# A change to a kernel

A Trainium2 kernel in raw Bass. Each change is traced through the code before it is run; then its result is given, and at the end why.

## The inputs

From the reference program:

~~~python
D_MODEL = 1024
BATCH = 1
SEQ = 512
DEPTH = 2
CHUNK = 64
D_CONV = D_MODEL // 4
CONV_WIDTH = 31
SB_HEAD_DIM = 64
D_SB = D_MODEL // 2
N_SB_HEADS = D_SB // SB_HEAD_DIM
RET_HEAD_DIM = 64
D_RET = D_MODEL // 4
N_RET_HEADS = D_RET // RET_HEAD_DIM
D_MIX = D_CONV + D_SB + D_RET
D_IN_PROJ = 2 * D_CONV + 3 * D_SB + 4 * D_RET
D_FF = ((8 * D_MODEL // 3 + 127) // 128) * 128
Q_BLOCK = 128
ROPE_BASE = 10000.0
EPS = 1e-6
DEPTH_2 = 1
MLA_WIDTH = D_MODEL // 2
MLA_V_DIM = 64
MLA_HEADS = MLA_WIDTH // MLA_V_DIM
MLA_QK_NOPE = 64
MLA_QK_ROPE = 32
MLA_Q_RANK = D_MODEL // 4
MLA_KV_RANK = D_MODEL // 8
ROPE_THETA = 10000.0
GDN_WIDTH = D_MODEL // 4
GDN_HEAD_DIM = 64
GDN_HEADS = GDN_WIDTH // GDN_HEAD_DIM
GDN_CONV = 4
POOL_WIDTH = D_MODEL - MLA_WIDTH - GDN_WIDTH
POOL_WINDOWS = (2, 4, 8, 16)
POOL_GROUPS = 4
POOL_GROUP_DIM = POOL_WIDTH // POOL_GROUPS
MIX_WIDTH = MLA_WIDTH + GDN_WIDTH + POOL_WIDTH
IN_PROJ_DIM = sum(IN_SIZES)
N_GROUPS = 4
EXPERTS_PER_GROUP = 8
def setup_inputs(seed=0):
    out = dict(first_inputs(seed))
    for name, value in second_inputs(seed + 1).items():
        if name != "x":
            out[name + "_2"] = value
    return out
def setup_inputs(seed=0):
    import zlib
    import numpy as np
    out = dict(_drawn_inputs(seed))
    spreads = {}
    factors = {'ffn1_norm': 2.707,
     'conv_ln_g': 4.112,
     'conv_ln_b': 4.161,
     'ret_norm_g': 4.755,
     'ffn2_norm': 3.888,
     'mla_q_norm_2': 8.0,
     'mla_kv_norm_2': 6.815,
     'gdn_out_norm_2': 17.42,
     'pool_scale_2': 9.701,
     'router_b_group_2': 26.716,
     'router_b_expert_2': 6.724}
    for name, (base, spread) in spreads.items():
        noise = np.random.default_rng([zlib.crc32(name.encode()), seed]).standard_normal(out[name].shape)
        drawn = base * np.exp(spread * noise) if base else spread * noise
        out[name] = __import__('jax').numpy.asarray(drawn.astype(out[name].dtype))
    for name, factor in factors.items():
        out[name] = (out[name] * factor).astype(out[name].dtype)
    return out
~~~

## The kernel

This version passes the check below. Parts that the changes do not touch are left out, as marked.

~~~python
from contextlib import ExitStack
import concourse.bass as bass
import numpy as np
from concourse import mybir
F32 = mybir.dt.float32
F32R = mybir.dt.float32r
U32 = mybir.dt.uint32
ACT = mybir.ActivationFunctionType
ALU = mybir.AluOpType
AXX = mybir.AxisListType.X
P = 128
T = 512
D = 1024
KD = D // P
NT = T // P
# ... lines 16 to 25 left out
HEAD = 64
# ... lines 27 to 29 left out
CONV_TAPS = 31
PAD = CONV_TAPS - 1
MLA_HEADS = 8
NOPE, ROPE = 64, 32
QK = NOPE + ROPE
# ... lines 35 to 38 left out
EXPERTS = 32
NBLOCK = EXPERTS + (2 * T - EXPERTS) // P
GROUPS = 4
PER_GROUP = EXPERTS // GROUPS
ALPHA = 2 ** 0.25
RMS_EPS, LN_EPS = 1e-6, 1e-5
BIG = 1e30
# ... lines 46 to 77 left out
    tt = np.arange(T)[None, :]
# ... lines 79 to 87 left out
    t["expert_id"] = np.tile(np.arange(EXPERTS)[None, :], (P, 1))
# ... lines 89 to 93 left out
    at, out = 0, {}
# ... lines 95 to 113 left out
ROW_AT, ROW_W = offsets([("dt_bias", GDN_HEADS), ("a_log", GDN_HEADS), ("router_b", GROUPS + EXPERTS)])
SCRATCH = {"h_rows": (T, D), "slot_token": (NBLOCK * P, 1), "block_rows": (NBLOCK * P, D)}
class Queue:
    def __init__(self, sem):
        self.sem, self.count, self.steps, self.reached = sem, 0, [], {}
    def wait(self, *marks):
        for sem, value in marks:
            if value > self.reached.get(id(sem), 0):
                self.reached[id(sem)] = value
                self.steps.append(lambda e, s=sem, v=value: e.wait_ge(s, v))
    def do(self, op, *marks):
        self.wait(*marks)
        self.count += 1
        self.steps.append(lambda e: op(e).then_inc(self.sem, 1))
        return self.sem, self.count
    def quiet(self, op, *marks):
        self.wait(*marks)
# ... lines 131 to 134 left out
class Buffer:
    def __init__(self, ap):
        self.ap, self.free = ap, ()
    def release(self, *marks):
        self.free = marks
class Rotation:
    def __init__(self, aps):
        self.buffers, self.n = [Buffer(a) for a in aps], 0
    def take(self):
        for _ in self.buffers:
            b = self.buffers[self.n % len(self.buffers)]
            self.n += 1
            if b.free is not None:
                break
        assert b.free is not None, "all taken, before their readers are queued"
        out = Buffer(b.ap)
        out.free, b.free = b.free, None
        out.release = lambda *marks, b=b: setattr_free(b, marks)
        return out
def setattr_free(b, marks):
    b.free = marks
def build(nc, io, stages=None):
    with ExitStack() as ctx:
# ... lines 158 to 164 left out
        rowp = sbuf("rowp", [1, ROW_W])
        small = sbuf("small", [P, 464])
# ... lines 167 to 169 left out
        V, A, PE, G = (Queue(sem(f"{n}_done")) for n in ("vector", "scalar", "tensor", "gpsimd"))
        S = Queue(sem("sync_unused"))
        slot_full = [sem(f"slot{i}_full") for i in range(NSLOT)]
        s_const, s_param, s_out = sem("common_tables_loaded"), sem("parameters_loaded"), sem("out_stored")
        s_tables = sem("tables_loaded")
        def tile(i, n=1):
            return arena[:, i * T:(i + n) * T]
        def K(name, a=0, b=None):
            group = next(g for g, (at_, _) in TABLE_AT.items() if name in at_)
            lo, hi = TABLE_AT[group][0][name]
            return tables[group][:, lo + a:(hi if b is None else lo + b)]
        def W(name, a=0, b=None):
            lo, hi = PARAM_AT[name]
            return param[:, lo + a:(hi if b is None else lo + b)]
        banks = Rotation([psum[:, i, :] for i in range(8)])
        arena, temps = None, None
        hid_hi = hid_lo = None
        phase, phases = [None], []
        def begin(name, tiles, temp_tiles, group=None, hidden=False):
# ... lines 189 to 198 left out
            arena = phase[0].enter_context(nc.sbuf_tensor(f"arena{n}", [P, tiles * T], F32))
            temps = Rotation([tile(i) for i in temp_tiles])
            if group:
                tables[group] = phase[0].enter_context(nc.sbuf_tensor(f"tables{n}", [P, TABLE_AT[group][1]], F32))
                dst = tables[group]
                G.steps.append(lambda e: e.dma_start(dst[:, :], io[group]).then_inc(s_tables, 16))
                loaded[0] += 16
        loaded = [0]
        def mm(out, lhsT, rhs, start, stop, *marks, last=False, loose=False):
            def op(e):
                return e.matmul(out, lhsT, rhs, start=start, stop=stop, skip_group_check=loose)
            return PE.do(op, *marks) if last else PE.quiet(op, *marks)
        holds_exp_ln = [False]
        def act(out, in_, func, *marks, scale=1.0, bias=0.0, accum=None):
            if func in (ACT.Exp, ACT.Ln) and not holds_exp_ln[0]:
                A.steps.append(lambda e: e.preload_act_table_set("natural_log_exp_and_others"))
                holds_exp_ln[0] = True
            elif func in (ACT.Silu, ACT.Sigmoid):
                holds_exp_ln[0] = False
            if accum is not None:
                return A.do(lambda e: e.activation(out, in_, func, bias=bias, scale=scale, accum_out=accum), *marks)
            return A.do(lambda e: e.activation(out, in_, func, bias=bias, scale=scale), *marks)
        def tt(out, a, b, op, *marks, q=V):
            return q.do(lambda e: e.tensor_tensor(out, a, b, op), *marks)
        def ts(out, a, s1, s2, op0, op1, *marks, q=V):
            if op1 is None:
                return q.do(lambda e: e.tensor_scalar(out, a, s1, None, op0), *marks)
            return q.do(lambda e: e.tensor_scalar(out, a, s1, s2, op0, op1), *marks)
        def stt(out, a, s, b, op0, op1, *marks):
            return V.do(lambda e: e.scalar_tensor_tensor(out=out, in0=a, scalar=s, in1=b, op0=op0, op1=op1), *marks)
        def copy(out, a, *marks, q=V):
            if q is A:
                return act(out, a, ACT.Copy, *marks)
            return q.do(lambda e: e.tensor_copy(out, a), *marks)
        def fence():
            marks = [q.last for q in (V, A, PE, G) if q.count]
            for q in (V, A, G):
                q.wait(*marks)
# ... lines 237 to 240 left out
        def load(src, width=SLOT):
# ... lines 242 to 245 left out
            S.wait(*slot_free[i])
            slot_free[i] = None
            S.steps.append(lambda e: e.dma_start(ring[:, i, 0:width], src).then_inc(slot_full[i], 16))
# ... lines 249 to 261 left out
            def __init__(self, items):
                self.items = list(items)[::-1]
                self.slot, self.raws, self.ready = None, [], []
# ... lines 265 to 283 left out
            def take(self):
                if not self.ready:
                    self.fill()
                got = self.ready.pop(0)
                self.fill()
                return got
# ... lines 290 to 312 left out
        def inv_root(out, ss, n, eps, *marks):
            m = act(out, ss, ACT.Ln, *marks, scale=1.0 / n, bias=K(eps)[0:out.shape[0]])
            return act(out, out, ACT.Exp, m, scale=-0.5)
# ... lines 316 to 323 left out
        A.steps.append(lambda e: e.dma_start(param[:, :], io["params"]).then_inc(s_param, 16))
        A.steps.append(lambda e: e.dma_start(tables["common"][:, :], io["common"]).then_inc(s_const, 16))
        A.steps.append(lambda e: e.dma_start(rowp[:, :], io["rows"]).then_inc(s_const, 16))
        for q in (V, A):
            q.wait((s_param, 16))
        class SquareSum:
            def __init__(self, n, stat="ones"):
                self.n, self.k, self.stat = n, 0, stat
                self.acc = temps.take() if n == 1 else sums.take()
                self.sum = self.acc.ap[:, 0:T]
            def add(self, src, *marks):
                self.k += 1
                if self.k == 1:
                    self.mark = act(self.sum, src, ACT.Square, *marks, *self.acc.free)
                    return
                buf = temps.take()
                m = act(buf.ap, src, ACT.Square, *marks, *buf.free)
                self.mark = tt(self.sum, self.sum, buf.ap, ALU.add, m, self.mark, q=G)
                buf.release(self.mark)
            def flush(self):
                assert self.k == self.n
                self.bank = banks.take()
                self.mark = mm(self.bank.ap, K(self.stat), self.sum, True, True, self.mark, *self.bank.free, last=True)
                self.acc.release(self.mark)
        class Normed:
            def __init__(self, gain, at):
                self.gain, self.at, self.stats, self.ready, self.r = gain, at, SquareSum(KD), [], None
            def add(self, d, *marks, h_read=()):
                t = temps.take()
                m = ts(t.ap, x[:, d, :], W(self.gain, self.at + d, self.at + d + 1), None, ALU.mult, None, *marks, *t.free)
                m = split(h_hi[:, d, :], h_lo[:, d, :], t.ap, m, *h_read, qlo=G)
                t.release(*m)
                self.ready.append(m)
# ... lines 357 to 381 left out
        def mod_columns():
# ... lines 383 to 385 left out
            for at, (j, acc, m) in enumerate(mod_waiting):
# ... lines 387 to 449 left out
        def mixer1(layer, h, r_tile, then):
# ... lines 451 to 459 left out
                def take(n, b, m):
                    mk = h.scaled(tile(dst + n), b.ap, m, scale=scale)
                    b.release(mk)
                    ready[dst + n] = mk
# ... lines 464 to 508 left out
            for q in (V, PE):
                q.wait((s_tables, loaded[0]))
            def rotate(dst):
                def take(n, b, m):
                    plain = temps.take()
                    mp = h.scaled(plain.ap, b.ap, m, *plain.free)
                    b.release(mp)
                    sw = banks.take()
                    ms = mm(sw.ap, K("swap64"), plain.ap, True, True, mp, *sw.free, last=True)
                    m1 = tt(tile(dst + n), plain.ap, K("cos64"), ALU.mult, mp)
                    turned = temps.take()
                    m2 = tt(turned.ap, sw.ap, K("sin64"), ALU.mult, ms, *turned.free)
                    sw.release(m2)
                    plain.release(m1, ms)
                    m3 = tt(tile(dst + n), tile(dst + n), turned.ap, ALU.add, m1, m2)
                    turned.release(m3)
                    ready[dst + n] = m3
# ... lines 526 to 534 left out
            def before_only(buf, queue_after):
                marks = []
                for kt in order:
                    blk = buf[:, part[kt][0]:part[kt][0] + P]
# ... lines 539 to 542 left out
            def sb_scores(i):
                rows = head_rows(i)
                q, k = tile(q_sb + i // 2), tile(k_sb + i // 2)
                bb = [banks.take() for _ in range(3)]
# ... lines 547 to 557 left out
                for bi, (a, b) in enumerate(spans):
                    ms = stt(sp.ap[:, a:b], bb[bi].ap[:, 0:b - a], 0.0, e.ap[:, a:b], ALU.max, ALU.add, me, *sp.free)
# ... lines 560 to 583 left out
            def conv_taps():
                for tap in range(CONV_TAPS):
                    for n in range(2):
                        at = (layer * 2 + n) * CONV_TAPS + tap
                        w = W("conv_w", at, at + 1)
                        src = vpad[:, n, tap:tap + T]
                        if tap == 0:
                            b0 = W("conv_b", layer * 2 + n, layer * 2 + n + 1)
# ... lines 592 to 600 left out
            def sb_mix(i, bb, sp, sp_ready, z_read):
                rows = head_rows(i)
                w = wts_.take()
                for kt in order:
# ... lines 605 to 610 left out
                    if kt == 0:
                        m_first = m
# ... lines 613 to 637 left out
            def ret_scores(i):
                rows = head_rows(i)
                out, s = [], softs.take()
                for kt in range(NT):
# ... lines 642 to 646 left out
                    ms = tt(s.ap[:, c:c + n], b.ap[:, 0:n], K(f"decay{i}", 0, n), ALU.mult, m, *s.free)
# ... lines 648 to 662 left out
            def conv_centre():
                mean = banks.take()
                for n in range(2):
                    m = mm(mean.ap, K("ones"), tile(acc + n), n == 0, n == 1, ready["conv", n], *mean.free, last=True)
                for n in range(2):
                    m1 = act(tile(k_sb + n), mean.ap, ACT.Copy, m, scale=-1.0 / 256)
                    m2 = tt(tile(acc + n), tile(acc + n), tile(k_sb + n), ALU.add, m1)
# ... lines 670 to 672 left out
            def conv_finish():
                var.flush()
                r = temps.take()
                mr = inv_root(r.ap, var.bank.ap, 256, "rms_eps", var.mark, *r.free)
                var.bank.release(mr)
                for n in range(2):
                    at = layer * 2 + n
# ... lines 680 to 692 left out
            var = SquareSum(2)
# ... lines 694 to 707 left out
            for n, (b, sv) in enumerate(pairs):
                sv.flush()
                r = temps.take()
                mr = inv_root(r.ap, sv.bank.ap, HEAD, "rms_eps", sv.mark, *r.free)
                sv.bank.release(mr)
                s = temps.take()
                ms = silu_of(s.ap, tile(g_r + n), ready[g_r + n], *s.free)
                m = tt(r.ap, b.ap, r.ap, ALU.mult, mr)
                b.release(m)
                at = layer * 2 + n
# ... lines 718 to 733 left out
        def mixer2(h_ready):
# ... lines 735 to 751 left out
                def take(n, b, m):
                    mk = copy(dst(n), b.ap, m, *m_pads, q=q)
                    b.release(mk)
                    ready[name, n] = mk
# ... lines 756 to 779 left out
            for q in (V, PE, G):
                q.wait((s_tables, loaded[0]))
# ... lines 782 to 795 left out
            def rotate(rows_ap, mp, *marks):
                sw = banks.take()
                r = slice(NOPE, QK)
                ms = mm(sw.ap[r, :], K("swap32")[r, NOPE:QK], rows_ap, True, True, mp, *sw.free, last=True)
                s = temps.take()
                m2 = tt(s.ap[r, :], sw.ap[r, :], K("sin32")[r, :], ALU.mult, ms, *s.free)
                sw.release(m2)
                m1 = tt(rows_ap, rows_ap, K("cos32")[r, :], ALU.mult, mp, ms)
                m3 = tt(rows_ap, rows_ap, s.ap[r, :], ALU.add, m1, m2)
# ... lines 805 to 808 left out
            for hd in range(MLA_HEADS):
# ... lines 810 to 814 left out
                m2 = copy(tile(kf + hd)[NOPE:QK, :], kr.ap[NOPE:QK, :], ready["kr"], q=G)
# ... lines 816 to 837 left out
            scale = QK ** -0.5
            mx, neg, rs = small[:, 96:128], small[:, 128:160], small[:, 160:192]
            def mla_scores(hd):
# ... lines 841 to 853 left out
                for b, p, n, c in out:
                    me = act(p, b.ap[:, 0:n], ACT.Exp, m, *whole.free, scale=scale, bias=neg[:, c:c + 1],
                             accum=rs[:, c:c + 1])
# ... lines 857 to 864 left out
            def mla_turn(whole, probs):
                bb, f = [banks.take() for _ in range(3)], flip.take()
# ... lines 867 to 891 left out
            def pool(g):
                src, m = ppad[:, g, :], ready["p", g]
                todo = [lo, hi]
                b = [sums.take(), sums.take()]
                rows = slice(0, P)
                for lvl in range(4):
# ... lines 898 to 901 left out
                    src = dst
                    if w in POOL_WINDOWS[2 * g:2 * g + 2]:
                        r_ = todo.pop(0)
# ... lines 905 to 924 left out
            def gdn_input(n):
# ... lines 926 to 928 left out
                for tap in range(GDN_TAPS):
                    w = W("gdn_conv", n * GDN_TAPS + tap, n * GDN_TAPS + tap + 1)
                    src = gpad[:, n, tap:tap + T]
# ... lines 932 to 953 left out
            def decay(hd):
# ... lines 955 to 986 left out
                for bank, rhs in ((ab_, tile(kb[f])), (qb_, qT(f))):
                    for t in range(NT):
                        sl = slice(t * P, (t + 1) * P)
                        mk = mm(bank.ap[:, sl], kT(f)[rows, sl], rhs[rows, sl], True, True, m_kb, unit[f], unit[2 + f],
                                *bank.free, last=True)
                for bank, dst, mask in ((ab_, AT + hd, "strict"), (qb_, QKT + hd, "incl")):
                    m3 = tt(tile(dst), bank.ap, dT.ap, ALU.mult, mk, m, scores_read)
# ... lines 994 to 1016 left out
            m2 = act(beta_c.rearrange("p (t n) -> p t n", t=NT), ab[:, :, 4:8], ACT.Exp, ready["ab"], scale=-1.0)
            m2 = ts(beta_c, beta_c, 1.0, None, ALU.add, None, m2)
            m2 = V.do(lambda e: e.reciprocal(beta_c, beta_c), m2)
# ... lines 1020 to 1085 left out
            for lv in range(6):
# ... lines 1087 to 1098 left out
                for hd in range(GDN_HEADS):
# ... lines 1100 to 1103 left out
                    for t in range(NT):
                        sl = slice(t * P, (t + 1) * P)
                        m = mm(b.ap[:, sl], B_[:, sl], K("ident") if lv == 0 else T_[:, sl], True, True, mb, *b.free,
                               *((t_ready[hd],) if lv else ()), last=True)
                    if lv == 0:
                        for t in range(NT):
                            sl = slice(t * P, (t + 1) * P)
# ... lines 1111 to 1117 left out
                    for t in range(NT):
                        sl = slice(t * P, (t + 1) * P)
# ... lines 1120 to 1156 left out
            for ch in range(T // CHUNK):
# ... lines 1158 to 1160 left out
                crow = slice(c0, c0 + CHUNK)
                csl = slice(ch * CHUNK, (ch + 1) * CHUNK)
                vbk = [banks.take(), banks.take()]
                for hd in range(GDN_HEADS):
                    f, par = hd // 2, hd % 2
                    rows = slice(HEAD * par, HEAD * par + HEAD)
# ... lines 1167 to 1172 left out
                for hd in range(GDN_HEADS):
                    f, par = hd // 2, hd % 2
                    rows = slice(HEAD * par, HEAD * par + HEAD)
# ... lines 1176 to 1178 left out
                for par in range(2):
                    u_ = uu.rearrange("p (t f q d) -> p t f q d", t=NT, f=2, q=2)[crow, t, :, par, :]
                    o_ = vn.rearrange("p (f q d) -> p f q d", f=2, q=2)[crow, :, par, :]
                    m_vn = tt(o_, u_, vbk[par].ap[crow, 0:2 * HEAD].rearrange("p (f d) -> p f d", f=2), ALU.subtract,
# ... lines 1183 to 1185 left out
                for hd in range(GDN_HEADS):
                    f, par = hd // 2, hd % 2
                    rows = slice(HEAD * par, HEAD * par + HEAD)
# ... lines 1189 to 1196 left out
                for hd in range(GDN_HEADS):
                    f, par = hd // 2, hd % 2
                    rows = slice(HEAD * par, HEAD * par + HEAD)
                    fs = slice(f * HEAD, (f + 1) * HEAD)
                    m_s.append(stt(after[rows, fs], state[rows, fs], tile(eB[f])[rows, (ch + 1) * CHUNK - 1:(ch + 1) * CHUNK],
                                   sbk[par].ap[rows, fs], ALU.mult, ALU.add, m, state_read))
                state_read = m_read
                for par in range(2):
                    sbk[par].release(m_s[-1])
                    rows = slice(HEAD * par, HEAD * par + HEAD)
                    m_o = copy(oT.rearrange("p (f n) -> p f n", f=2)[rows, :, csl],
                               obk[par].ap[rows, 0:2 * HEAD].rearrange("p (f d) -> p f d", f=2), mo, q=A)
                    obk[par].release(m_o)
            for f in range(2):
                s, r = gtemps_late[f]
                o_ = oT[:, f * T:(f + 1) * T]
                m = act(tile(s), o_, ACT.Square, m_o)
                b = banks.take()
                m = mm(b.ap, K("sum64"), tile(s), True, True, m, *b.free, last=True)
                m = inv_root(tile(r), b.ap, HEAD, "rms_eps", m)
                b.release(m)
                m = stt(o_, o_, W("gdn_g"), tile(r), ALU.mult, ALU.mult, m)
                m2 = silu_of(tile(s), tile(z_t + f), m)
                m = tt(o_, o_, tile(s), ALU.mult, m, m2)
                ready["y", 4 + f, 0] = ready["y", 4 + f, 1] = split(h_hi[:, 4 + f, :], h_lo[:, 4 + f, :], o_, m,
# ... lines 1222 to 1247 stand in the diff
            out = []
            for k in range(KD):
                t = Buffer(plain[:, k, :]) if plain is not None else temps.take()
                m = ts(t.ap, x[:, k, :], mod[:, sc + k:sc + k + 1], mod[:, sh + k:sh + k + 1], ALU.mult, ALU.add,
                       x_ready[k], *t.free)
                if plain is None:
                    m = split(h_hi[:, k, :], h_lo[:, k, :], t.ap, m, PE.last, qlo=G)
                    t.release(*m)
                out.append(m)
            return out
        def gated(d, src, which, m, release=None):
            gt = which * 3 * KD + 2 * KD + d
            s = temps.take()
            m = ts(s.ap, src, mod[:, gt:gt + 1], None, ALU.mult, None, m, *s.free)
            if release:
                release(m)
# ... lines 1264 to 1341 stand in the diff
                for u in range(t + 1):
                    mr = mm(o, K("before") if u == t else K("ones"), both[:, u * EXPERTS:(u + 1) * EXPERTS], u == 0,
                            u == t, m, *rank.free, last=True)
            count = banks.take()
# ... lines 1346 to 1351 stand in the diff
                m = tt(total, total, run, ALU.add, m)
            count.release(m)
            m = V.do(lambda e: e.tensor_tensor_scan(run, K("ones")[:, 0:EXPERTS], total, 0.0, ALU.mult, ALU.add), m)
# ... lines 1355 to 1382 stand in the diff
                    out=slots, out_offset=bass.IndirectOffsetOnAxis(ap=dest_u[:, c:c + 1], axis=0),
                    in_=K("token_id")[:, c // 2:c // 2 + 1], in_offset=None).then_inc(s_scatter, 16))
            G.wait((s_scatter, 16 * 2 * NT))
            tok_rows = at(16, P)
            G.steps.append(lambda e: e.dma_start(tok_rows[0:NBLOCK, :], slots.rearrange("(b p) o -> b (p o)", p=P)).then_inc(s_back, 16))
            b = banks.take()
            m = PE.do(lambda e: e.transpose(b.ap[:, 0:NBLOCK], tok_rows[0:NBLOCK, :], K("ident")[0:NBLOCK, 0:NBLOCK]),
                      (s_back, 16), *b.free)
            tok_u = small[:, 208:208 + NBLOCK].bitcast(U32)
            m_tok = copy(tok_u, b.ap[:, 0:NBLOCK], m)
            b.release(m_tok)
            NG = 3
            gathered = [at(17 + 2 * i, D) for i in range(NG)]
            s_gather = [sem(f"gathered{i}") for i in range(NG)]
            gather_free = [()] * NG
            turned = Rotation([at(23 + 2 * i, D) for i in range(2)])
            hid = Rotation([at(27, CW), arena[:, 27 * T + CW:28 * T]])
            hid_t = Rotation([at(28, CW), arena[:, 28 * T + CW:29 * T]])
            outs = Rotation([at(29 + 2 * i, D) for i in range(3)])
            s_y = [sem(f"block_rows_stored{i}") for i in range(3)]
            G.wait((s_rows, 16 * NT), m_tok)
            def gather(blk):
                i = blk % NG
                G.wait(*gather_free[i])
                G.steps.append(lambda e: e.indirect_dma_start(
                    out=gathered[i], out_offset=None, in_=io["h_rows"],
                    in_offset=bass.IndirectOffsetOnAxis(ap=tok_u[:, blk:blk + 1], axis=0)).then_inc(s_gather[i], 16))
                return i, (s_gather[i], 16 * (blk // NG + 1))
            def turn(blk, g):
# ... lines 1412 to 1414 left out
                for half in range(2):
                    b = banks.take()
                    for k in range(4):
                        m = PE.do(lambda e, o=b.ap[:, k * P:(k + 1) * P], s=gathered[i][:, (4 * half + k) * P:(4 * half + k + 1) * P]:
                                  e.transpose(o, s, K("ident")), full, *b.free)
                    mk = copy(x_t.ap[:, half * T:(half + 1) * T], b.ap, m, *x_t.free, q=(A, V)[half])
# ... lines 1421 to 1425 left out
            def expert_load(name, blk, half, marks=()):
                def src(e):
                    if blk not in expert_of:
                        expert_of[blk] = e.value_load(bexp_u[0:1, blk:blk + 1], min_val=0, max_val=EXPERTS - 1)
                    w = io[name][bass.DynSlice(expert_of[blk], 1)]
                    w = w.rearrange("a p c -> (a p) c")
                    return w if half is None else w[:, half * SLOT:(half + 1) * SLOT]
                return load_with(src)
# ... lines 1434 to 1436 left out
            def load_with(src):
                i, use = n_moe[0] % MOE_SLOTS, n_moe[0] // MOE_SLOTS + 1
                n_moe[0] += 1
                S.wait(*moe_free[i])
                moe_free[i] = None
                S.steps.append(lambda e: e.dma_start(moe_ring[:, i, :], src(e)).then_inc(moe_full[i], 16))
                return i, (moe_full[i], 16 * use)
            def gate_up(blk, x_t, x_marks):
                b = banks.take()
                for half in range(2):
                    i, full = expert_load("moe_in", blk, half)
# ... lines 1448 to 1466 left out
            def down(blk, ht, m_ht):
# ... lines 1468 to 1480 left out
                A.wait(*marks)
                A.steps.append(lambda e: e.dma_start(io["block_rows"][blk * P:(blk + 1) * P, :], ob.ap).then_inc(s_y[blk % 3], 16))
                ob.release((s_y[blk % 3], 16 * (blk // 3 + 1)))
            S.wait(*start, m_blk)
# ... lines 1485 to 1498 left out
            G.wait(*[(s_y[i], 16 * len(range(i, NBLOCK, 3))) for i in range(3)])
# ... lines 1500 to 1507 left out
            bb = [banks.take() for _ in range(KD)]
# ... lines 1509 to 1534 left out
        def run():
# ... lines 1536 to 1542 left out
            for q in (V, A, PE, G):
                q.wait((s_const, 32))
            for layer in range(DEPTH):
# ... lines 1546 to 1548 left out
                if layer == 0:
                    def aside():
                        if len(mod_waiting) == 4:
                            mod_columns()
                        mod_step(n_steps[0], c_ready)
                        n_steps[0] += 1
# ... lines 1555 to 1562 left out
                if layer == 0:
                    mod_columns()
                    for a in (KD, 4 * KD):
                        sl = mod[:, a:a + 2 * KD]
                        mod_marks.append(ts(sl, sl, 1.0, None, ALU.add, None, *mod_marks))
                if stage("ffn1"):
                    return
                begin("mixer1", 43, range(35, 42), "first")
# ... lines 1571 to 1574 left out
                for d in range(KD):
                    h.add(d, mixed_[d], h_read=(PE.last,))
# ... lines 1577 to 1582 left out
                    h = nxt
                else:
                    stats = SquareSum(KD)
                    ffn(h, tile(12), lambda d, m, h_read: stats.add(x[:, d, :], m))
                if stage("ffn2"):
                    return
            begin("mixer2", 43, range(40, 43), "second")
            stats.flush()
            r = temps.take()
            m = inv_root(r.ap, stats.bank.ap, D, "rms_eps", stats.mark, *r.free)
            stats.bank.release(m)
            xr = [stt(x[:, k, :], x[:, k, :], W("final_norm", k, k + 1), r.ap, ALU.mult, ALU.mult, m) for k in range(KD)]
            r.release(xr[-1])
            if stage("first"):
                return
            hr = modulate(xr, 0)
            y_ready = mixer2(hr)
            if stage("mixed"):
                fence()
                for k in range(KD):
# ... lines 1603 to 1614 stand in the diff
            phase[0].close()
            phase[0] = None
            split_ctx.close()
            begin("experts", 43, range(35, 43))
# ... lines 1619 to 1637 stand in the diff
            for s in S.steps:
                s(e)
        @block.scalar
        def _(e):
            for s in A.steps:
                s(e)
        @block.vector
        def _(e):
            for s in V.steps:
                s(e)
        @block.gpsimd
        def _(e):
            for s in G.steps:
                s(e)
        @block.tensor
        def _(e):
            for s in PE.steps:
                s(e)
def column_chunks(w):
    *lead, k, n = w.shape
# ... lines 1658 to 1663 left out
def pack(i):
    a = {k: np.asarray(v) for k, v in i.items()}
    w2 = a["w_in_2"][0]
    perm = np.concatenate([np.arange(0, 384), np.arange(320, 416), np.arange(1440, 1448), np.arange(0, 24),
                           np.arange(416, 1440), np.arange(1448, 1704)])
    params = {
# ... lines 1670 to 1680 left out
        "router_w": np.concatenate([a["router_w_group_2"][0], a["router_w_expert_2"][0]], 1)
        .reshape(KD, P, 36).transpose(1, 0, 2).reshape(P, -1),
        "ln1_g": feature_columns(a["ln1_g_2"]), "ln1_b": feature_columns(a["ln1_b_2"]),
        "ln2_g": feature_columns(a["ln2_g_2"]), "ln2_b": feature_columns(a["ln2_b_2"]),
    }
    return {
# ... lines 1687 to 1697 left out
        "w_in2": column_chunks(w2[:, perm]),
# ... lines 1699 to 1706 left out
def kernel(**inputs):
# ... lines 1708 to 1711 left out
    io = {k: nc.dram_tensor(k, v.shape, mybir.dt.from_np(v.dtype), kind="ExternalInput").ap() for k, v in arrays.items()}
    for name, shape in SCRATCH.items():
        io[name] = nc.dram_tensor(name, shape, F32, kind="Internal").ap()
    io["outT"] = nc.dram_tensor("outT", (D, T), F32, kind="ExternalOutput").ap()
# ... lines 1716 to 1718 left out
~~~

## The check

Each version is built for the chip and then run in the instruction-level simulator with its race detector on. The run must end, and the outputs must be finite and agree with the reference within bounds. A version can fail by a data race, a semaphore race, a deadlock, NaN or inf, wrong values, a read of memory that it has not written, or a refusal by the build. The simulator fills memory that was never written with NaN and refuses most reads of bytes that still belong to an earlier tile.

## Change 1, to the kernel above

~~~diff
--- before.py
+++ after.py
@@ -1222,26 +1222,38 @@
                                                                     qlo=(V, G)[f])
             return [(*ready["y", n, 0], *ready["y", n, 1]) for n in range(KD)]
         gtemps_late = ((36, 37), (38, 39))
-        def layer_norm(marks, gain, shift):
-            mean = banks.take()
-            for k in range(KD):
-                m = mm(mean.ap, K("ones"), x[:, k, :], k == 0, k == KD - 1, marks[k], *mean.free, last=True)
-            mu = Buffer(tile(0))
-            m = act(mu.ap, mean.ap, ACT.Copy, m, V.last, scale=-1.0 / D)
-            mean.release(m)
-            var = SquareSum(KD)
+        class Mean:
+            def __init__(self):
+                self.bank, self.todo = banks.take(), []
+            def add(self, d, m):
+                self.todo.append((d, m))
+                if len(self.todo) > 1:
+                    self.product()
+            def product(self):
+                d, m = self.todo.pop(0)
+                self.mark = mm(self.bank.ap, K("ones"), x[:, d, :], d == 0, d == KD - 1, m, *self.bank.free, last=True)
+        def layer_norm(mean, gain, shift):
+            while mean.todo:
+                mean.product()
+            mu = temps.take()
+            m = act(mu.ap, mean.bank.ap, ACT.Copy, mean.mark, *mu.free, scale=-1.0 / D)
+            mean.bank.release(m)
+            var = banks.take()
             for k in range(KD):
                 mc_ = tt(x[:, k, :], x[:, k, :], mu.ap, ALU.add, m)
-                var.add(x[:, k, :], mc_)
-            var.flush()
+                sq = temps.take()
+                ms = act(sq.ap, x[:, k, :], ACT.Square, mc_, *sq.free)
+                mv = mm(var.ap, K("ones"), sq.ap, k == 0, k == KD - 1, ms, *var.free, last=True)
+                sq.release(mv)
+            mu.release(mc_)
             r = temps.take()
-            m = inv_root(r.ap, var.bank.ap, D, "ln_eps", var.mark, *r.free)
-            var.bank.release(m)
+            m = inv_root(r.ap, var.ap, D, "ln_eps", mv, *r.free)
+            var.release(m)
             out = []
             for k in range(KD):
                 m1 = stt(x[:, k, :], x[:, k, :], W(gain, k, k + 1), r.ap, ALU.mult, ALU.mult, m)
-                out.append(ts(x[:, k, :], x[:, k, :], W(shift, k, k + 1), None, ALU.add, None, m1))
-            r.release(out[-1])
+                out.append(act(x[:, k, :], x[:, k, :], ACT.Identity, m1, bias=W(shift, k, k + 1)))
+            r.release(m1)
             return out
         def modulate(x_ready, which, plain=None):
             sh, sc = which * 3 * KD, which * 3 * KD + KD
@@ -1264,78 +1276,78 @@
             m = stt(x[:, d, :], x[:, d, :], ALPHA, s.ap, ALU.mult, ALU.add, m)
             s.release(m)
             return m
-        def route(h, h_ready):
-            nat = small[:, 320:448]
+        def route(h, h_ready, work):
+            def area(at_, n, dt=None):
+                a = work[:, at_:at_ + NT * n]
+                return (a if dt is None else a.bitcast(dt)).rearrange("p (t n) -> p t n", t=NT)
             ids, wts = small[:, 96:104], small[:, 104:112]
+            w_ = wts.rearrange("p (t k) -> p t k", t=NT)
+            g8, top, e_, idx = area(0, 8), area(32, 8), area(64, 4), area(80, 8, U32)
+            gi, gp, d2 = (area(a, 1) for a in (112, 116, 120))
+            lg, keep_ = area(128, EXPERTS), area(256, EXPERTS)
+            m_pad = V.do(lambda e: e.memset(g8[:, :, GROUPS:8], -BIG))
+            b = banks.take()
+            logits = b.ap[:, 0:NT * 36].rearrange("p (t n) -> p t n", t=NT)
             for t in range(NT):
-                b = banks.take()
                 for k in range(KD):
-                    mm(b.ap[:, 0:36], h[:, k, t * P:(t + 1) * P], W("router_w", 36 * k, 36 * k + 36), k == 0, False,
+                    mm(logits[:, t, :], h[:, k, t * P:(t + 1) * P], W("router_w", 36 * k, 36 * k + 36), k == 0, False,
                        h_ready[k], *b.free)
-                m = mm(b.ap[:, 0:36], K("ones")[0:1, :], rowp[0:1, 8:44], False, True, last=True)
-                g8, top, e_ = nat[:, 0:8], nat[:, 8:16], nat[:, 16:24]
-                m1 = copy(g8[:, 0:4], b.ap[:, 0:4], m)
-                m1 = copy(g8[:, 4:8], K("pad"), m1)
-                m1 = V.do(lambda e: e.max(top, g8), m1)
-                idx = small[:, 448:456].bitcast(U32)
-                m1 = V.do(lambda e: e.max_index(idx, top, g8), m1)
-                gi, gp, ng = nat[:, 24:25], nat[:, 25:26], nat[:, 26:27]
-                m1 = copy(gi, idx[:, 0:1], m1)
-                m1 = ts(ng, top[:, 0:1], -1.0, None, ALU.mult, None, m1)
-                ma = act(e_[:, 0:4], g8[:, 0:4], ACT.Exp, m1, bias=ng, accum=gp)
-                m_gp = V.do(lambda e: e.reciprocal(gp, gp), ma)
-                lg, keep_ = nat[:, 32:64], nat[:, 64:96]
-                m1 = ts(nat[:, 27:28], gi, float(PER_GROUP), None, ALU.mult, None, m1)
-                m1 = ts(keep_, K("expert_id"), nat[:, 27:28], None, ALU.subtract, None, m1)
-                m1 = ts(lg, keep_, 0.0, None, ALU.is_ge, None, m1)
-                m1 = ts(keep_, keep_, float(PER_GROUP), None, ALU.is_lt, None, m1)
-                m1 = tt(keep_, keep_, lg, ALU.mult, m1)
-                m1 = ts(lg, keep_, 1.0, BIG, ALU.subtract, ALU.mult, m1)
-                m1 = tt(keep_, keep_, b.ap[:, 4:36], ALU.mult, m1)
-                b.release(m1)
-                m1 = tt(lg, lg, keep_, ALU.add, m1)
-                m1 = V.do(lambda e: e.max(top, lg), m1)
-                m1 = V.do(lambda e: e.max_index(idx, top, lg), m1)
-                m1 = copy(ids[:, 2 * t:2 * t + 2], idx[:, 0:2], m1)
-                d2 = nat[:, 30:31]
-                m1 = tt(d2, top[:, 1:2], top[:, 0:1], ALU.subtract, m1)
-                m1 = act(d2, d2, ACT.Exp, m1)
-                w1, w2 = wts[:, 2 * t:2 * t + 1], wts[:, 2 * t + 1:2 * t + 2]
-                m1 = ts(w1, d2, 1.0, None, ALU.add, None, m1)
-                m1 = V.do(lambda e, w1=w1: e.reciprocal(w1, w1), m1)
-                m1 = tt(w1, w1, gp, ALU.mult, m1, m_gp)
-                m1 = tt(w2, w1, d2, ALU.mult, m1)
-            return ids, wts, m1
+                m = mm(logits[:, t, :], K("ones")[0:1, :], rowp[0:1, 8:44], False, True, last=True)
+            def top8(src, m):
+                for t in range(NT):
+                    m = V.do(lambda e, t=t: e.max(top[:, t, :], src[:, t, :]), m)
+                for t in range(NT):
+                    m = V.do(lambda e, t=t: e.max_index(idx[:, t, :], top[:, t, :], src[:, t, :]), m)
+                return m
+            m1 = copy(g8[:, :, 0:GROUPS], logits[:, :, 0:GROUPS], m, m_pad)
+            m1 = top8(g8, m1)
+            m2 = tt(e_, g8[:, :, 0:GROUPS], top[:, :, 0:1].to_broadcast([P, NT, GROUPS]), ALU.subtract, m1)
+            m2 = act(e_, e_, ACT.Exp, m2)
+            m1 = copy(gi, idx[:, :, 0:1], m1)
+            m1 = ts(gi, gi, float(PER_GROUP), None, ALU.mult, None, m1)
+            m1 = tt(keep_, K("expert_id").unsqueeze(1).to_broadcast([P, NT, EXPERTS]), gi.to_broadcast([P, NT, EXPERTS]),
+                    ALU.subtract, m1)
+            m1 = ts(lg, keep_, 0.0, None, ALU.is_ge, None, m1)
+            m1 = ts(keep_, keep_, float(PER_GROUP), None, ALU.is_lt, None, m1)
+            m1 = tt(keep_, keep_, lg, ALU.mult, m1)
+            m1 = ts(lg, keep_, 1.0, BIG, ALU.subtract, ALU.mult, m1)
+            m1 = tt(keep_, keep_, logits[:, :, GROUPS:36], ALU.mult, m1)
+            b.release(m1)
+            m1 = tt(lg, lg, keep_, ALU.add, m1)
+            m1 = top8(lg, m1)
+            m_ids = copy(ids.rearrange("p (t k) -> p t k", t=NT), idx[:, :, 0:2], m1)
+            m1 = tt(d2, top[:, :, 1:2], top[:, :, 0:1], ALU.subtract, m1)
+            m3 = act(d2, d2, ACT.Exp, m1)
+            yield ids, wts, m_ids
+            m2 = V.do(lambda e: e.tensor_reduce(gp, e_, AXX, ALU.add), m2)
+            m2 = V.do(lambda e: e.reciprocal(gp, gp), m2)
+            m1 = ts(w_[:, :, 0:1], d2, 1.0, None, ALU.add, None, m3)
+            m1 = V.do(lambda e: e.reciprocal(w_[:, :, 0:1], w_[:, :, 0:1]), m1)
+            m1 = tt(w_[:, :, 0:1], w_[:, :, 0:1], gp, ALU.mult, m1, m2)
+            tt(w_[:, :, 1:2], w_[:, :, 0:1], d2, ALU.mult, m1)
+            yield
         def moe(h, h_ready):
             def at(first, n):
                 return arena[:, first * T:first * T + n]
+            zero, slots = at(15, P), io["slot_token"]
             s_rows, s_init, s_scatter, s_back = (sem(n) for n in ("h_rows", "slots_cleared", "slots_scattered", "slots_read"))
-            rows_buf = [at(0, D), at(2, D), at(4, D), at(6, D)]
-            for t in range(NT):
-                for half in range(2):
-                    b = banks.take()
-                    for k in range(4):
-                        d = 4 * half + k
-                        m = PE.do(lambda e, o=b.ap[:, k * P:(k + 1) * P], i_=h[:, d, t * P:(t + 1) * P]:
-                                  e.transpose(o, i_, K("ident")), h_ready[d], *b.free)
-                    m = copy(rows_buf[t][:, half * T:(half + 1) * T], b.ap, m, q=(A, V)[half])
-                    b.release(m)
-                    if half == 0:
-                        m0 = m
-                S.wait(m0, m)
-                S.steps.append(lambda e, t=t: e.dma_start(io["h_rows"][t * P:(t + 1) * P, :], rows_buf[t]).then_inc(s_rows, 16))
+            mz = G.do(lambda e: e.memset(zero[0:NBLOCK, :], 0.0))
+            G.wait(mz)
+            G.steps.append(lambda e: e.dma_start(slots.rearrange("(b p) o -> b (p o)", p=P), zero[0:NBLOCK, :]).then_inc(s_init, 16))
             start = [q.last for q in (V, A, PE, G)]
-            ids, wts, m_route = route(h, h_ready)
+            routing = route(h, h_ready, at(14, T))
+            ids, wts, m_route = next(routing)
             picks = at(8, 2 * NT * EXPERTS)
             both = at(9, NT * EXPERTS)
             prod = at(10, 2 * NT * EXPERTS)
             run, total = at(11, EXPERTS), arena[:, 11 * T + 64:11 * T + 64 + EXPERTS]
             first = arena[:, 11 * T + 128:11 * T + 128 + EXPERTS]
-            for c in range(2 * NT):
-                m = ts(picks[:, c * EXPERTS:(c + 1) * EXPERTS], K("expert_id"), ids[:, c:c + 1], None, ALU.is_equal, None, m_route)
-            for t in range(NT):
-                m = tt(both[:, t * EXPERTS:(t + 1) * EXPERTS], picks[:, 2 * t * EXPERTS:(2 * t + 1) * EXPERTS],
-                       picks[:, (2 * t + 1) * EXPERTS:(2 * t + 2) * EXPERTS], ALU.add, m)
+            picks_ = picks.rearrange("p (c n) -> p c n", n=EXPERTS)
+            picks4 = picks.rearrange("p (t k n) -> p t k n", t=NT, k=2)
+            both_ = both.rearrange("p (t n) -> p t n", n=EXPERTS)
+            m = tt(picks_, K("expert_id").unsqueeze(1).to_broadcast([P, 2 * NT, EXPERTS]),
+                   ids.unsqueeze(2).to_broadcast([P, 2 * NT, EXPERTS]), ALU.is_equal, m_route)
+            m = tt(both_, picks4[:, :, 0, :], picks4[:, :, 1, :], ALU.add, m)
             rank = banks.take()
             for t in range(NT):
                 o = rank.ap[:, t * EXPERTS:(t + 1) * EXPERTS]
@@ -1346,6 +1358,20 @@
             for t in range(NT):
                 mc = mm(count.ap[:, 0:EXPERTS], K("ones"), both[:, t * EXPERTS:(t + 1) * EXPERTS], t == 0, t == NT - 1,
                         *count.free, last=True)
+            rows_buf = [at(0, D), at(2, D), at(4, D), at(6, D)]
+            for t in range(NT):
+                for half in range(2):
+                    b = banks.take()
+                    for k in range(4):
+                        d = 4 * half + k
+                        m = PE.do(lambda e, o=b.ap[:, k * P:(k + 1) * P], i_=h[:, d, t * P:(t + 1) * P]:
+                                  e.transpose(o, i_, K("ident")), h_ready[d], *b.free)
+                    m = copy(rows_buf[t][:, half * T:(half + 1) * T], b.ap, m, q=A)
+                    b.release(m)
+                    if half == 0:
+                        m0 = m
+                S.wait(m0, m)
+                S.steps.append(lambda e, t=t: e.dma_start(io["h_rows"][t * P:(t + 1) * P, :], rows_buf[t]).then_inc(s_rows, 16))
             m = ts(total, count.ap[:, 0:EXPERTS], 0.0, None, ALU.is_gt, None, mc)
             for lim in (128.0, 256.0, 384.0):
                 m = ts(run, count.ap[:, 0:EXPERTS], lim, None, ALU.is_gt, None, m)
@@ -1355,28 +1381,26 @@
             m = tt(first, run, total, ALU.subtract, m)
             m_first = ts(first, first, float(P), None, ALU.mult, None, m)
             ends = at(12, NBLOCK * EXPERTS)
-            for blk in range(NBLOCK):
-                m = ts(ends[:, blk * EXPERTS:(blk + 1) * EXPERTS], run, float(blk), None, ALU.is_le, None, m_first)
+            ends_ = ends.rearrange("p (b n) -> p b n", n=EXPERTS)
+            for b0 in range(0, NBLOCK, EXPERTS):
+                n = min(EXPERTS, NBLOCK - b0)
+                if b0:
+                    m = ts(total, run, float(b0), None, ALU.subtract, None, m)
+                m = tt(ends_[:, b0:b0 + n, :], (total if b0 else run).unsqueeze(1).to_broadcast([P, n, EXPERTS]),
+                       K("expert_id")[:, 0:n].unsqueeze(2).to_broadcast([P, n, EXPERTS]), ALU.is_le, m, m_first)
             bexp = small[:, 128:128 + NBLOCK]
             m = V.do(lambda e: e.tensor_reduce(bexp, ends.rearrange("p (b n) -> p b n", n=EXPERTS), AXX, ALU.add), m)
             bexp_u = small[:, 168:168 + NBLOCK].bitcast(U32)
             m_blk = ts(bexp_u, bexp, float(EXPERTS - 1), None, ALU.min, None, m)
             dest, dest_u = small[:, 112:120], small[:, 120:128].bitcast(U32)
-            for t in range(NT):
-                r_ = rank.ap[:, t * EXPERTS:(t + 1) * EXPERTS]
-                m = tt(both[:, t * EXPERTS:(t + 1) * EXPERTS], r_, first, ALU.add, mr, mc, m_first)
-                for k in range(2):
-                    c = 2 * t + k
-                    sl = slice(c * EXPERTS, (c + 1) * EXPERTS)
-                    m1 = tt(prod[:, sl], picks[:, sl], both[:, t * EXPERTS:(t + 1) * EXPERTS], ALU.mult, m)
+            m = tt(both_, rank.ap[:, 0:NT * EXPERTS].rearrange("p (t n) -> p t n", n=EXPERTS),
+                   first.unsqueeze(1).to_broadcast([P, NT, EXPERTS]), ALU.add, mr, mc, m_first)
+            for k in range(2):
+                m1 = tt(prod.rearrange("p (t k n) -> p t k n", t=NT, k=2)[:, :, k, :], picks4[:, :, k, :], both_, ALU.mult, m)
             rank.release(m)
             m = V.do(lambda e: e.tensor_reduce(dest, prod.rearrange("p (c n) -> p c n", n=EXPERTS), AXX, ALU.add), m1)
             m_dest = copy(dest_u, dest, m)
-            zero = at(15, P)
-            mz = G.do(lambda e: e.memset(zero[0:NBLOCK, :], 0.0))
-            G.wait(mz)
-            slots = io["slot_token"]
-            G.steps.append(lambda e: e.dma_start(slots.rearrange("(b p) o -> b (p o)", p=P), zero[0:NBLOCK, :]).then_inc(s_init, 16))
+            next(routing)
             G.wait((s_init, 16), m_dest)
             for c in range(2 * NT):
                 G.steps.append(lambda e, c=c: e.indirect_dma_start(
@@ -1603,12 +1627,12 @@
                     m = copy(x[:, k, :], h_hi[:, k, :].bitcast(F32))
                 return
             begin("out", 24, range(8, 16))
-            xr = [None] * KD
+            mean = Mean()
             def take(d, b, m):
-                xr[d] = gated(d, b.ap, 0, m, b.release)
+                mean.add(d, gated(d, b.ap, 0, m, b.release))
             out_project(y_ready, take)
             assert not weights.items and not weights.raws and not weights.ready
-            xr = layer_norm(xr, "ln1_g", "ln1_b")
+            xr = layer_norm(mean, "ln1_g", "ln1_b")
             if stage("ln1"):
                 return
             fence()
@@ -1619,19 +1643,27 @@
             h = sbuf_phase("h", [P, KD, T])
             hr = modulate(xr, 1, h)
             bb, m = moe(h, hr)
-            xr = [gated(d, bb[d].ap, 1, m, bb[d].release) for d in range(KD)]
-            layer_norm(xr, "ln2_g", "ln2_b")
+            for d in range(KD):
+                m = gated(d, bb[d].ap, 1, m, bb[d].release)
+                if d == 0:
+                    mean = Mean()
+                mean.add(d, m)
+            out_ready.extend(layer_norm(mean, "ln2_g", "ln2_b"))
         seen = {}
-        mod_marks, n_steps = [], [0]
+        mod_marks, n_steps, out_ready = [], [0], []
         def stage(name):
             seen[name] = seen.get(name, 0) + 1
             return stages == f"{name}.{seen[name]}"
         run()
         phase[0].close()
         split_ctx.close()
-        S.wait(V.last)
-        S.steps.append(lambda e: e.dma_start(io["outT"].rearrange("(t p) n -> p t n", p=P), x[:, :, :]).then_inc(s_out, 16))
-        S.wait((s_out, 16))
+        if not out_ready:
+            out_ready = [V.last] * KD
+        for d in range(0, KD, 2):
+            S.wait(*out_ready[d:d + 2], V.last if stages else out_ready[d])
+            S.steps.append(lambda e, d=d: e.dma_start(io["outT"][d * P:(d + 2) * P, :].rearrange("(t p) n -> p t n", p=P),
+                                                      x[:, d:d + 2, :]).then_inc(s_out, 16))
+        S.wait((s_out, 16 * (KD // 2)))
         block = ctx.enter_context(nc.Block())
         @block.sync
         def _(e):
~~~

### Trace

1. Hunks in order.
 - `layer_norm`: becomes a `Mean` class holding one bank, fed as x tiles finish. Squares go through `temps` into a `var` bank, and the shift moves to ScalarE `Identity`.
 - `route`: becomes a generator over `work`, with one logits bank of NT*36 = 144 columns. Scratch moves from `small` to slices of `work`, and the function yields between ids and weights.
 - `moe` head: `zero` at tile 15 is cleared first, `start` is taken earlier, and `at(14, T)` is given to `route`. Picks and both each become one instruction, picks with broadcast operands.
 - Row transposes and `h_rows` stores move after the count matmuls, with all their copies on A.
 - `ends` is built in two chunks, and dest is batched. `next(routing)` comes after `m_dest`.
 - Tail: `Mean` users, `out_ready`, and four output DMAs on `s_out`.

2. `Mean` in the last phase: `bb` holds eight banks. At d=0 `gated(..., bb[0].release)` runs first, then `mean = Mean()` takes a bank. `take` scans eight buffers and finds bank 0, whose `free` is the V mark. The first product waits on `*self.bank.free`. Later d wait on their own `m`; the while loop sends product 7 with `stop` true. For the first phase `out_project` is left out, so its bank count is not judged.

3. Does centring overwrite x while the mean matmuls still read it? `m = act(mu.ap, ..., mean.mark, ...)` waits for the last product, and each `tt` waits for `m`. MATMULs complete in program order, so d=0..7 have all been read. Each Square waits on `mc_`, each var matmul waits on `ms`, and `inv_root` waits on `mv`, so x is free when `stt` rewrites it. `out.append(act(... m1 ...))` orders ScalarE behind V. Operands are SBUF with a [P,1] bias, which ScalarE takes.

4. Logits bank: t=0 writes columns 0..35, t=3 writes 108..143. The `start` of t=1 clears bits across the bank, but t=0's group has already finished with its rowp matmul, so its data stay. `copy(g8..., m, m_pad)` waits on the final matmul. `b.release(m1)` follows the last read, `logits[:, :, GROUPS:36]`.

5. Scratch map in `work`, offsets in floats from 14*512 = 7168:
 - g8 0..31, top 32..63, e_ 64..79, idx 80..111;
 - gi 112..115, gp 116..119, d2 120..123;
 - lg 128..255, keep_ 256..383.

 These are disjoint within 512. `g8[:, :, 4:8]` is written by the memset and 0:4 by the copy, so `max` reads written bytes only.

6. What else lives in tile 14? `picks` is 4096..4351, `both` 4608..4735, `prod` 5120..5375, and run/total/first sit in tile 11. `ends = at(12, NBLOCK * EXPERTS)` needs NBLOCK = 32 + (1024-32)//128 = 32+7 = 39, so 39*32 = 1248 floats. It starts at 6144 and ends at 7392, which is 224 floats into tile 14. In the earlier code those 224 floats had no printed user; now they carry g8, top, e_, idx, gi, gp, d2 and part of lg.

7. Are those values dead when `ends` is written? Loop by hand: b0=0, n=32 writes 6144..7167, outside `work`. b0=32, n=7 first sets `total = run - 32`, then writes `ends_[:, 32:39, :]`, which is 7168..7391. That covers e_ at 7232..7247 (block 34, columns 0..15) and d2 at 7288..7291 (block 35, columns 24..27). The weights half reads `e.tensor_reduce(gp, e_, ...)` and `ts(w_[:, :, 0:1], d2, ...)`, both after the later `next(routing)`. So both exponentials are replaced by comparison results of 0 or 1 before they are read.

8. Is ScalarE's write at least ordered against that V write? `m2 = act(e_, e_, ACT.Exp, m2)` and `m3 = act(d2, d2, ACT.Exp, m1)` run on A. V first waits for m2 and m3 in the second half of `route`. The waits up to `ends` are:
 - picks on `m_route` = `m_ids`, a V mark;
 - rank and count matmuls on V marks and on the `free` marks of banks queued before;
 - `ts(total, ..., mc)` on PE;
 - then V marks through `m_first`.

 No mark of A later than these Exps is in the chain. The A row copies are queued after the count matmuls, so `mc` does not imply them. PE never waits on m2 or m3 before `mc`. The engines are independent processors ordered only through semaphores, as the Trainium skill's architecture page states. Hence Exp on e_ and d2 and the second `ends` write are unordered accesses to the same SBUF bytes.

9. Does the V chain order the other tile-14 users? g8, top, idx, gi, lg are written on V, and each following step waits through `m1` to `m_ids`. `top` and d2's subtract end before `m3`; `m1 = tt(d2, ...)` is earlier on V but is not awaited by picks. A's Exp on d2 does wait on it, and A is not awaited, so the d2 bytes remain the exposed ones together with e_.

10. Remaining places. `zero` at 7680 lies beyond 7392, so the early memset is clear of `ends`. The scatter waits `(s_init, 16), m_dest`. `rows_buf` fills tiles 0..7; S waits `m0, m` per t, and G later waits `16 * NT` on `s_rows`. Banks for eight row takes: rank and count stay held (`free` None) and `take` skips them. Output: four DMAs reach 64, and `16 * (KD // 2)` is 64. Each DMA waits two ScalarE marks.

11. Weighing: if only the values were watched, blocks 34 and 35 would mostly hold ones, giving gp near 1/4 and d2 near 1, finite but wrong weights for the combination. That appears only later, in the output. The unordered pair, ScalarE's Exp on e_/d2 against VectorE's `ends_[:, 32:39, :]`, is met first, when the later of the two is issued, on every schedule, since no wait joins them. The forecast is a reported data race, with wrong expert weights behind it.

Verdict before the run: it fails with a data race (chance of passing: 3 in 100).

### Result

The version failed with a data race.

~~~text
RaceCondition: Single-core race (core 0)
WRITE(arena8) without proper synchronization with prior op WRITE(arena8) which is Activation instruction #1068, but this WRITE is only synchronized with Activation instructions through #1067.
Prior Instruction I-4040 : ACT Activation wait:S[vector_done]>=1643 out=[dt.float32@arena8_set+7232:[[22016, 128], [1, 16]]] in=[dt.float32@arena8_set+7232:[[22016, 128], [1, 16]], 0, 1, 0] func=ActivationFunctionType.Exp  update:S[scalar_done]++1
Current Instruction I-8269 : DVE TensorTensor wait:S[vector_done]>=1676 out=[dt.float32@arena8_set+7168:[[22016, 128], [1, 224]]] in=[dt.float32@arena8_set+5696:[[22016, 128], [0, 7], [1, 32]], dt.float32@common_tables_set+515:[[683, 128], [1, 7], [0, 32]]] op=AluOpType.is_le  update:S[vector_done]++1
~~~

## Trying a fix

Steps 6 to 8 found this. I-4040 is ScalarE's Exp on `e_` at 7232; I-8269 is the VectorE `is_le` write of 224 floats from 7168, blocks 32 to 38 of `ends`. `at(14, T)` put live scratch there, so `work` needs disjoint bytes.

~~~diff
--- before.py
+++ after.py
@@ -1336,5 +1336,5 @@
             G.steps.append(lambda e: e.dma_start(slots.rearrange("(b p) o -> b (p o)", p=P), zero[0:NBLOCK, :]).then_inc(s_init, 16))
             start = [q.last for q in (V, A, PE, G)]
-            routing = route(h, h_ready, at(14, T))
+            routing = route(h, h_ready, arena[:, 15 * T + P:16 * T])
             ids, wts, m_route = next(routing)
             picks = at(8, 2 * NT * EXPERTS)
~~~

The scratch needs 384 floats and now fills 7808 to 8191: after `zero` at 7680 to 7807, before `tok_rows` at 8192, and clear of `ends`, which stops at 7391. Both exponentials then survive until the second half of `route`, whose reads wait for `m2` and `m3`. The remaining risk is an unprinted user of those bytes, or a fault in the later row, expert or output code that the early stop hid. Chance of passing: 86 in 100.

The patched version passed the check.

The run confirms that the bytes behind `zero` can hold the scratch in the simulator; the patched version was not run on a chip. The patch cures the fault: the two regions are now disjoint, no wait is added, and nothing of the change is given up. The run does not test the row, expert or output hunks one by one. The feared hidden fault did not show, and the printed lines show no other place to mend.

## Why change 1 failed

Engines are ordered only through semaphores, as the Trainium skill's architecture page states. Before the change the scratch lay in `small`, so `ends` shared no bytes with it.

A chip would be harmed: even when the Exps finish first, `ends` replaces both results before `e.tensor_reduce(gp, e_, ...)` and the weights read them; a late Exp could also corrupt `ends`.

The trace in hindsight. The forecast was right. Steps 6 to 8 decided it; the message names only the `e_` pair, and the `d2` pair was not reported. Step 6 is false in "those 224 floats had no printed user": the old loop `for blk in range(NBLOCK)` wrote blocks 32 to 38 of `ends` there. Step 2's "finds bank 0" is not shown: the code gives only whichever bank `bb[0]` holds. Step 11's second fault, lost `e_` and `d2`, follows from the code, but its values "near 1/4" and "near 1" are a guess, not run. The patched version's pass settles in the simulator the doubts about `Mean`, the logits bank and the output stores, including the first phase left unjudged in step 2.

To carry over. When scratch moves into a hand-laid arena, compute each neighbour's full extent in elements, not its starting tile. When a consumer is split off and deferred, list which engine waits disappear from the code in between.
